# Transformer block with three attention branches, top-k indexing and routed experts

A Trainium2 kernel in Tile, and a series of changes to it. Each change is traced through the code, then its result is given.

The kernel normalises and projects 1024 tokens, builds split-precision queries and keys, runs attention for eight blocks of 128 queries, and then runs a router and 32 experts. In the attention loop each block in `ORDER` gives three stages: compressed plus full scores, window scores, and index-masked scores; while one stage's scores run, the previous stage's probability products run in `groups`. TensorE writes the scores to `s2` tiles and the transposed probabilities to `tr` tiles in PSUM, VectorE and ScalarE move them to `pg` and `pth` tiles in SBUF, and `av` adds the products into one PSUM bank that `out` copies to `oT`. For window stages with i >= 4 the first and the diagonal key block are folded into one 128-column block, and its product splits them again into four `pth` tiles. Tile derives waits from the tiles' accesses, and `behind` adds edges by hand: order only by default, a synchronised edge when `sync` is True.

## The inputs

The reference program's inputs, by name, type and shape:

~~~text
x: float32 [1, 1024, 1024]
positions: int32 [1, 1024]
norm_mix: float32 [1, 1024]
w_in: float32 [1, 1024, 4288]
pe_k: float32 [1, 32, 64]
w1_k: float32 [1, 2048, 128]
w2_k: float32 [1, 128, 64]
pe_v: float32 [1, 32, 64]
w1_v: float32 [1, 2048, 128]
w2_v: float32 [1, 128, 64]
w_br_a: float32 [1, 512, 1024]
w_br_b: float32 [1, 512, 1024]
w_out: float32 [1, 1024, 1024]
norm_ffn: float32 [1, 1024]
w_group: float32 [1, 1024, 4]
b_group: float32 [1, 4]
w_expert: float32 [1, 1024, 32]
b_expert: float32 [1, 32]
w_gate_up: float32 [1, 32, 1024, 512]
w_down: float32 [1, 32, 256, 1024]
norm_final: float32 [1024]
~~~

## The kernel

This version passes the check below. Parts that the changes do not touch are left out, as marked.

~~~python
import math
from contextlib import ExitStack
import numpy as np
import concourse.bass as bass
import concourse.tile as tile
from concourse import mybir
from concourse.masks import make_identity
F32 = mybir.dt.float32
F32R = mybir.dt.float32r
BF = mybir.dt.bfloat16
I32 = mybir.dt.int32
U32 = mybir.dt.uint32
AF = mybir.ActivationFunctionType
OP = mybir.AluOpType
AX = mybir.AxisListType
PSUM = bass.MemoryType.PSUM
DRAM = bass.MemoryType.DRAM
P = 128
S = 1024
D = 1024
NT = S // P
KD = D // P
EPS = 1e-6
NEG = -1e30
NCAU = -2e38
SENT = -3e38
TOPK = 256
NCOUNT = 7
NCM = 7
NH, NH2 = 2, 2
NX, NXN = 4, 3
RATE = (1, 2)
RK = 69
MSE = None
EV = (1, 0)
NPG = 18
NPT = 5
NB = 4
NCR = 10
NXG = 3
NL = 2
FMODE = "aaaaadad"
FSEQ = tuple(("ATCS".index(w[0]), int(w[1])) for w in "A0 A1 A2 T0 A3 C0 S0 T1 A4 A5 C1 S1 T2 A6 A7 C2 S2 T3 C3 S3".split())
PF = 3
LO = "dpppppp"
CP0 = 3
QND = range(8)
STO = 0
VAD = 1
FOLD = 1
NGT, NWR, NWH = 6, 2, 2
GE, WOC, WBE = "sp", 1, "sp"
DVN = (0, 1, 2)
HSP = 8
MST = 7
WHEN = (((1, 1, (0, 2)), (4, 2, (0, 1)), (5, 2, (0, 3)), (2, 1, (0, 7)), (3, 1, (1, 1)), (0, 0, (1, 5))),
        ((1, 1, (0, 2)), (4, 2, (0, 1)), (5, 2, (0, 3)), (2, 1, (0, 7)), (3, 1, (1, 1)), (0, 0, (1, 5)), (4, 1, (1, 7))))
END = ((2, 1), (5, 2), (3, 1), (4, 1), (5, 1))
NY = 2
NGH, NGL = 4, 3
NCL = 1
NCE = "pool"
GF = 4
ORDER = (2, 3, 7, 6, 5, 1, 4, 0)
HALVES = ((slice(0, 64), slice(64, 128)), (slice(64, 128), slice(0, 64)))
C_QA, C_KA, C_VA, C_QI, C_KI, C_WI = 0, 512, 576, 640, 896, 928
C_QB, C_KV, C_GB, C_GA, C_GTB, C_END = 936, 1448, 2216, 2240, 3264, 4288
TWO_PI_1, TWO_PI_2 = 6.25, 0.03125
_R = 2 * math.pi - 6.28125
TWO_PI_3 = float(np.float32(math.ldexp(round(math.ldexp(_R, 21)), -21)))
TWO_PI_4 = float(np.float32(_R - TWO_PI_3))
MAGIC = 1.5 * 2.0 ** 23
# ... lines 73 to 82 left out
def r32(ap):
    return ap.bitcast(F32R)
def f32(ap):
    return ap.bitcast(F32)
def emit(tc, A):
# ... lines 88 to 90 left out
    def mkpool(stack, name, bufs=1, **kw):
        return stack.enter_context(tc.tile_pool(name=name, bufs=bufs, **kw))
    dram = mkpool(es, "dram", space=DRAM)
    cst = mkpool(es, "cst", side="left")
    def rsqrt(pl, out, v, w=1, bufs=2):
        i = pl.tile([P, w], I32, name="rsq_i", bufs=bufs)
        z = pl.tile([P, w], F32, name="rsq_z", bufs=bufs)
        u = pl.tile([P, w], F32, name="rsq_u", bufs=bufs)
# ... lines 99 to 114 left out
    st2 = cst.tile([P, 6], F32, name="st2")
    dve.memset(st2, 0.0)
    act.activation(st2, st2, AF.Square)
    ident = cst.tile([P, P], F32, name="ident")
    make_identity(nc, ident)
    identr = cst.tile([P, P], F32R, name="identr")
    dve.tensor_copy(identr, ident)
    identb = cst.tile([P, P], BF, name="identb")
    dve.tensor_copy(identb, ident)
    def dtap(src, offset, ap):
        return bass.AP(tensor=src.tensor, offset=src.offset + offset, ap=ap)
    pm = ExitStack()
    small = mkpool(pm, "small", side="left")
    vA = small.tile([P, NT, 64], F32, name="vA")
    qiN = small.tile([P, NT, 8, 32], F32, name="qbias")
    gat = small.tile([P, NT, 24], F32, name="gat")
    st1 = small.tile([P, 6], F32, name="st1")
# ... lines 132 to 138 left out
    kist = scp.tile([P, S], F32R, name="kist")
    raw = scp.tile([P, NT, 32], F32, name="raw")
    hp = mkpool(p1, "hp", side="right")
    cos = hp.tile([P, NT, 32], F32, name="cos")
    sin = hp.tile([P, NT, 32], F32, name="sin")
    hTh = hp.tile([P, KD, S], F32R, name="hTh")
    hTl = hp.tile([P, KD, S], F32R, name="hTl")
    ps1 = mkpool(p1, "ps1", space=PSUM)
    W0 = 288
    def load_chunk(cols, eng):
        W = sum(n for _, n in cols)
        hi = wp.tile([P, KD, W0], F32R, name="wh", bufs=2)
        lo = wp.tile([P, KD, W0], F32R, name="wl", bufs=2)
        for k in range(0, KD, 2):
            raw = wp.tile([P, 2, W0], F32, name="wr", bufs=2)
# ... lines 154 to 169 left out
    def prefetch(n=1):
        if not coming and chunks:
            coming.append(load_chunk(*chunks.pop(0)))
            coming.append(0)
            coming.append(None)
        while n and coming and coming[1] < KD // 2:
            coming[1:] = [coming[1] + 1, next(coming[0])]
            n -= 1
    def next_chunk():
        prefetch(KD // 2)
        r = coming[2]
        coming.clear()
        return r
    def mm3(ps, lh, ll, rh, rl, first, last):
        pe.matmul(ps, lh, rh, start=first, stop=False)
        pe.matmul(ps, lh, rl, start=False, stop=False)
        pe.matmul(ps, ll, rh, start=False, stop=last)
    late = []
    later = [[], []]
    def flush():
        todo = later[0] + late + later[1]
        later[:] = [], []
        late.clear()
        for f in todo:
            f()
    def project(t, hi, lo, W):
        todo = later[0] + late
        later[:] = later[1], []
        late.clear()
        ps = project_(t, hi, lo, W)
        if t >= PF:
            prefetch()
        for f in todo:
            f()
        return ps
    def project_(t, hi, lo, W):
        ps = ps1.tile([P, 512], F32, name="pj", bufs=2)
        for k in range(KD):
            mm3(ps[:, :W], hTh[:, k, t * P:(t + 1) * P], hTl[:, k, t * P:(t + 1) * P],
                hi[:, k, :W], lo[:, k, :W], k == 0, k == KD - 1)
        return ps
    def rope(pl, out, src, t, H, half, eng=(nc.vector, nc.vector)):
# ... lines 212 to 215 left out
        a = pl.tile([P, H, 2, half], F32, name=f"ra{H}_{half}", bufs=1)
        b = pl.tile([P, H, 2, half], F32, name=f"rb{H}_{half}", bufs=1)
# ... lines 218 to 221 left out
    def list_part(pl, t, j, pos_, bufs=2):
        r = pl.tile([P, P], F32, name="rone", bufs=bufs)
        dve.tensor_scalar(r, iop, pos_, None, op0=OP.is_equal)
        g = pl.tile([P, 2, 32], F32, name="gone", bufs=bufs)
        dve.tensor_scalar(g[:, 0], asg[:, t, j], tid1[:, t:t + 1], None, op0=OP.mult)
        dve.tensor_scalar(g[:, 1], asg[:, t, j], wgt[:, t, j:j + 1], None, op0=OP.mult)
        return r, g
    def list_mm(ps, rg, first, last):
        pe.matmul(ps[:, :64], rg[0], rg[1].rearrange("p a b -> p (a b)"), start=first, stop=last)
    def make_list(pl, ps, nm, as_f32=False):
        e = pl.tile([P, 32], F32, name="le" + nm, bufs=1)
        dve.tensor_scalar(e, ps[:, 0:32], 0.5, None, op0=OP.is_lt)
        f = pl.tile([P, 32], F32, name="lf" + nm, bufs=1)
        dve.scalar_tensor_tensor(f, e, pad1, ps[:, 0:32], op0=OP.mult, op1=OP.add)
        w = pl.tile([P, 32], F32, name="lw" + nm, bufs=1)
# ... lines 237 to 240 left out
        i = pl.tile([P, 32], I32, name="li" + nm, bufs=1)
# ... lines 242 to 244 left out
    pc = ExitStack()
    cp = mkpool(pc, "cp", side="right", reuse_waits="tile")
    with ExitStack() as pa:
        xp = mkpool(pa, "xp", bufs=2, side="left")
        rt = mkpool(pa, "rt", side="left")
        gmix = rt.tile([P, D], F32, name="gmix")
        xts = []
        def load_x(t):
            xt = xp.tile([P, D], F32, name="xt", bufs=NX)
            sp.dma_start(xt, A["x"][0, t * P:(t + 1) * P, :])
            xts.append(xt)
# ... lines 256 to 260 left out
        T2 = [cp.tile([P, 2, S + 1], F32, name=f"T2{j}") for j in range(2)]
        def rope_tables():
            posi = rt.tile([NT, P], I32, name="posi")
            act.dma_start(posi, A["positions"].rearrange("o (t p) -> (o t) p", p=P))
            posf = rt.tile([NT, P], F32, name="posf")
            dve.tensor_copy(posf, posi)
            pps = ps1.tile([P, 512], F32, name="tr", bufs=2)
            pe.transpose(pps[:, :NT], posf, ident[:NT, :NT])
            pos = rt.tile([P, NT], F32, name="pos")
            dve.tensor_copy(pos, pps[:, :NT])
            inv = rt.tile([P, 32], F32, name="inv")
            act.dma_start(inv, dtap(A["inv_freq"], 0, [[0, P], [1, 32]]))
            ang = rt.tile([P, NT, 32], F32, name="ang")
            dve.tensor_tensor(ang, pos[:, :, None].to_broadcast([P, NT, 32]),
                              inv[:, None, :].to_broadcast([P, NT, 32]), op=OP.mult)
            kk = rt.tile([P, NT, 32], F32, name="kk")
# ... lines 277 to 281 left out
            PI = 3.1415925
# ... lines 283 to 291 left out
        ss = rt.tile([P, NT], F32, name="ss")
        rs = rt.tile([P, NT], F32, name="rs")
        for g in ((0,), (1,), (2, 3), (4, 5), (6, 7)):
            xgs = {}
            for t in g:
                if t >= 3:
                    load_x(t)
                jk = xp.tile([P, D], BF, name="jk", bufs=1)
                act.activation(jk, xts[t], AF.Square, accum_out=ss[:, t:t + 1])
                xgs[t] = xp.tile([P, D], F32, name="xg", bufs=NXN)
# ... lines 302 to 306 left out
            for t in g:
# ... lines 308 to 312 left out
                tr = ps1.tile([P, 1024], F32, name="s2", bufs=2)
# ... lines 314 to 324 left out
                kd = cp.tile([P, 2, 2, 64], F32, name="kvd", bufs=2)
                act.copy(kd.rearrange("p j h d -> p (j h d)"), ps[:, :256])
                def post(t=t, kd=kd):
                    c = t * P
                    at = (slice(1 + c, 1 + c + P), slice(c, c + P))
                    tr = ps1.tile([P, 512], F32, name="tr", bufs=2)
# ... lines 331 to 341 left out
    w1 = []
    w1p = mkpool(pc, "w1p", side="left", reuse_waits="tile")
    for j, nm in enumerate(("k", "v")):
        w1.append(w1p.tile([P, 16, P], F32, name=f"w1{nm}"))
        tc.keep_in_program_order(sp.dma_start(w1[j], dtap(A["w1_" + nm], 0, [[P, P], [P * P, 16], [1, P]])))
    w2 = cp.tile([P, 2, 64], F32, name="w2")
    w2d = cp.tile([P, 2, 64], F32, name="w2d")
    pen = cp.tile([16, 2, P], F32, name="pen")
    for j, nm in enumerate(("k", "v")):
        act.dma_start(w2[:, j], A["w2_" + nm][0])
        act.dma_start(pen[:, j], A["pe_" + nm][0].rearrange("(a b) d -> a (b d)", b=2))
    dve.tensor_copy(w2d, w2[:, 0:1, :].to_broadcast([P, 2, 64]))
    kc = small.tile([P, 2, 2, 64], F32R, name="kc")
    vc = small.tile([64, 2, 64], F32, name="vc")
    zs = {}
    onesf = cp.tile([P, 1], F32, name="onesf")
    dve.memset(onesf, 1.0)
    ZE = dve
    def compress_pe(j):
        tr = ps1.tile([P, 512], F32, name="tr", bufs=2)
        pe.transpose(tr[:, :16], pen[:, j], ident[:16, :16])
        peT = cp.tile([P, 16], F32, name="peT", bufs=2)
        dve.tensor_copy(peT, tr[:, :16])
        zw = cp.tile([P, P], F32, name="zw", bufs=2)
# ... lines 366 to 369 left out
    def compress_bias(j):
        zb_ = ps1.tile([P, 512], F32, name="tr", bufs=2)
        pe.matmul(zb_[:, :1], zs[j], onesf, start=True, stop=True)
        zbs = cp.tile([P, 1], F32, name="zbs", bufs=2)
        dve.tensor_copy(zbs, zb_[:, :1])
        zs[j] = zbs
    def compress_in(j):
        zp = ps1.tile([P, 512], F32, name="tr", bufs=2)
# ... lines 378 to 380 left out
        z = cp.tile([P, 2, 64], F32, name="z", bufs=2)
        dve.memset(z[:, :, 63:64], 0.0)
        sg = cp.tile([P, 2, 63], F32, name="zsg")
# ... lines 384 to 386 left out
    def compress_out(j):
        o2 = ps1.tile([P, 512], F32, name="tr", bufs=2)
        z = zs[j]
        if j == 0:
            pe.matmul(o2[:, :P], w2d.rearrange("p a b -> p (a b)"), z.rearrange("p a b -> p (a b)"), start=True, stop=True)
            o2v = o2[:, :P].rearrange("p (h n) -> p h n", h=2)
            act.activation(kc[:, 0], o2v, AF.Copy, scale=0.125)
            dve.scalar_tensor_tensor(kc[:, 1], o2v, 0.125, f32(kc[:, 0]), op0=OP.mult, op1=OP.subtract)
        else:
            for h in range(2):
                pe.matmul(o2[:64, h * 64:h * 64 + 64], z[:, h], w2[:, 1], start=True, stop=True)
            o2v = o2[:64, :P].rearrange("p (h n) -> p h n", h=2)
            act.copy(vc, o2v)
    kA = small.tile([P, 2, S], F32R, name="kA")
    with ExitStack() as pi:
        ip = mkpool(pi, "ip", bufs=2, side="left", reuse_waits="tile")
        hi, lo = next_chunk()
        kraw = ip.tile([P, NT, 32], F32, name="kraw", bufs=1)
        G = 4
        tb = [P, G, 2, 16]
        ra = ip.tile(tb, F32, name="rak", bufs=1)
        rb = ip.tile(tb, F32, name="rbk", bufs=1)
        def keys(g):
            ts_ = slice(g, g + G)
            src = kraw[:, ts_].rearrange("p t (a b) -> p t a b", a=2)
            out = ip.tile(tb, F32, name="qr")
# ... lines 413 to 416 left out
            ks = ip.tile([P, G, 2, 2, 32], F32R, name="ks")
# ... lines 418 to 422 left out
            def turn():
                tr = ps1.tile([P, 512], F32, name="tr", bufs=2)
                for t in range(G):
                    pe.transpose(r32(tr[:, t * P:(t + 1) * P]), ks[:, t].rearrange("p a b c -> p (a b c)"), identr)
                dve.tensor_copy(kist[:, g * P:(g + G) * P], tr)
# ... lines 428 to 449 left out
    def index_units(ip):
        def split(t):
            r = []
            for g in range(2):
                qs = ip.tile([P, 4, 2, 2, 32], F32R, name="qsi", bufs=2)
                qb_ = qiN[:, t, 4 * g:4 * g + 4, None, :].to_broadcast([P, 4, 2, 32])
                act.activation(qs[:, :, 0], qb_, AF.Copy)
                dve.tensor_tensor(qs[:, :, 1], qb_, f32(qs[:, :, 0]), op=OP.subtract)
                r.append(qs)
            return r
        def trans(qss):
            r = []
            for g, qs in enumerate(qss):
                qT = ip.tile([P, 4, P], F32R, name="qT", bufs=3)
                tr = ps1.tile([P, 512], F32, name="tr", bufs=2)
# ... lines 465 to 473 left out
        for t in range(2, NT):
# ... lines 475 to 477 left out
            for h in range(8):
                s2 = ps1.tile([P, 1024], F32, name="s2", bufs=2)
# ... lines 480 to 489 left out
                if h == 7:
                    jk = ip.tile([P, 1024], F32, name="jks", bufs=1)
# ... lines 492 to 500 left out
    qscr = dram.tile([3, NT, P, 8 * P], F32, name="qscr")
    gscr = dram.tile([16, P, S], F32, name="gscr")
    pix = ExitStack()
    scq = mkpool(pix, "scq", side="right", reuse_waits="tile")
    sc = scq.tile([P, 33 * P], F32, name="sc")
    with ExitStack() as pk:
        kq = mkpool(pk, "kq", bufs=2, side="right", reuse_waits="tile")
        kaN = kq.tile([P, NT, 2, 32], F32, name="kaN", bufs=1)
        pu = ExitStack()
        units = index_units(mkpool(pu, "ix", side="right", reuse_waits="tile"))
        def qstack(srcs, t, c):
            def post():
                n = len(srcs)
                tr = ps1.tile([P, 512], F32, name="tr", bufs=2)
# ... lines 515 to 519 left out
                for j, (br, _) in enumerate(srcs):
                    qTs = []
                    for x, (r, o) in enumerate(HALVES):
                        qTs.append(kq.tile([P, 2, P], F32R, name=f"qTs{x}"))
# ... lines 524 to 529 left out
        def kpost(kr, t):
            tr = ps1.tile([P, 512], F32, name="tr", bufs=2)
# ... lines 532 to 540 left out
        def kapost(ka, t):
            tr = ps1.tile([P, 512], F32, name="tr", bufs=2)
# ... lines 543 to 549 left out
        def roped(ps, t):
            qn = kq.tile([P, 4, 64], F32, name="qn", bufs=4)
            (dve.tensor_copy if t in QND else act.copy)(qn, ps[:, 0:256].rearrange("p (h d) -> p h d", h=4))
            qr = kq.tile([P, 4, 64], F32, name="qr", bufs=4)
            rope(kq, *(x.rearrange("p h (a b) -> p h a b", a=2) for x in (qr, qn)), t, 4, 32, (pool, pool, pool, pool))
            return qn, qr
        def step(t):
            for _ in range(RATE[t % 2]):
                next(units, None)
# ... lines 559 to 577 left out
        kB = [kp.tile([P, 2, 2, S], F32R, name=f"kB{x}") for x in range(2)]
        hi, lo = next_chunk()
        for t in range(NT):
            ps = project(t, hi, lo, 256)
            _, kr = roped(ps, t)
            if t % 4 == 0:
                ka = kq.tile([P, 4, 64], F32, name="ka")
                cs, sn = (x[:, t:t + 4, None].to_broadcast([P, 4, 2, 32]) for x in (cos, sin))
                ra, rb = (kq.tile([P, 4, 2, 32], F32, name=n, bufs=1) for n in ("ra4_32", "rb4_32"))
# ... lines 587 to 595 left out
    with ExitStack() as pk:
        kq = mkpool(pk, "gq", bufs=2, side="left", reuse_waits="tile")
        bias = small.tile([P, 33 * P], BF, name="qbias")
        tkc = small.tile([P, 3, 6], F32, name="tkc")
        act.dma_start(tkc, A["tk_const"].rearrange("p (a b) -> p a b", a=3))
        with ExitStack() as pt:
            kt = mkpool(pt, "kt", side="left")
            def sm(name, shape=(P, 6), dt=F32, bufs=1):
                return kt.tile(list(shape), dt, name=name, bufs=bufs)
# ... lines 605 to 622 left out
            def count():
                for t in range(2, NT):
                    n = (t + 1) * P
                    cj = kt.tile([P, S], BF, name="y", bufs=2)
                    dve.tensor_scalar(cj[:, :n], sc[:, soff[t]:soff[t] + n], th[:, t - 2:t - 1], None, op0=OP.is_ge,
                                      op1=OP.add, accum_out=cnt[:, t - 2:t - 1])
# ... lines 629 to 661 left out
            okp = ps1.tile([P, 512], F32, name="tr", bufs=2)
# ... lines 663 to 671 left out
            for t in range(2, NT):
                n = (t + 1) * P
                x_ = sc[:, soff[t]:soff[t] + n]
                y = kt.tile([P, S], F32, name="y", bufs=2)
# ... lines 676 to 687 left out
            with tc.If(fv > 0):
                for t in range(2, NT):
                    n = (t + 1) * P
                    y = kt.tile([P, S], F32, name="y", bufs=2)
# ... lines 692 to 697 left out
        for c in range(8):
            hi, lo = next_chunk()
            for m in range(2):
                for n in range(2):
                    ps = ps1.tile([P, 512], F32, name="pj", bufs=2)
# ... lines 703 to 706 left out
                    gt = kq.tile([P, 512], F32, name="gt")
# ... lines 708 to 711 left out
    vB = kp2.tile([P, NT, 4, 64], F32, name="vB")
# ... lines 713 to 721 left out
    oT = [otp.tile([P, 4, S], F32, name=f"oT{b}") for b in range(2)]
    with ExitStack() as pa:
        ap_ = mkpool(pa, "ap", side="left", reuse_waits="tile")
        ps2 = mkpool(pa, "ps2", space=PSUM, reuse_waits="tile")
        cmask = ap_.tile([P, NT, 64], BF, name="cmask")
        dve.memset(cmask, 0.0)
        pool.affine_select(cmask, cmask, pattern=[[P, NT], [-16, 64]], compare_op=OP.is_ge, fill=NEG, base=-31,
                           channel_multiplier=1)
        causal = ap_.tile([P, S], BF, name="causal")
# ... lines 731 to 733 left out
        window = ap_.tile([P, 5 * P], BF, name="window")
# ... lines 735 to 737 left out
        parts = ap_.tile([P, 2, P], BF, name="parts")
# ... lines 739 to 741 left out
        vrow = ap_.tile([P, 1], F32, name="vrow")
# ... lines 743 to 745 left out
        def evac(out, in_):
            ev[0] += 1
            if ev[0] % 2:
                act.activation(out, in_, AF.Copy)
            else:
                dve.tensor_copy(out, in_)
        CS = pool
        def flat(tr, n):
            ev[0] += 1
            h = ap_.tile([P, 512], F32, name="pth", bufs=NPT)
            return h[:n], (act.copy if EV[ev[0] % len(EV)] else dve.tensor_copy)(h[:n], tr[:n])
        def behind(i, j, sync=False):
            cl = mybir.DependencyClass
            tc.add_manual_dep(i.ins, j.ins.name, mybir.DependencyInfo(cl.Sync if sync else cl.NoSync, mybir.DependencyReason.DATA),
                              reason="side by side")
        row = []
        def av(av, v, pts, first, last):
            a = pe.matmul(av[:64, :], v(0), pts[0][0], start=first, stop=last)
            for j, sync in row:
                if j is not pts[0][1]:
                    behind(a, j, sync)
            b = pe.matmul(av[64:, :], v(1), pts[1][0], start=first, stop=last)
            behind(b, a)
            row[:] = [(b, False)]
        def place(h):
            return h // 4 * 4 + h % 2 * 2 + h % 4 // 2
        def load_q(br, i):
            q = ap_.tile([P, 8, P], F32R, name="q", bufs=4)
            pool.dma_start(q.rearrange("p a b -> p (a b)"), qscr[br, i])
            return q
        def stage(i, q, keys, j0, gate, masked, vidx, avf, first, last, win=False):
            n = (i - j0 + 1) * P
            fold = win and i >= 4 and FOLD
            n_ = n - P if fold else n
            pgs = {}
            st = {}
            def score(h):
                g, hh = divmod(h, 4)
                if hh == 0:
                    st[g] = (ap_.tile([P, 4], F32, name="nm", bufs=4), ap_.tile([P, 4], F32, name="sm_", bufs=4))
# ... lines 786 to 789 left out
                for x in range(2):
                    if n_ > 512 or x == 0:
                        pg = ap_.tile([P, S], F32, name="pg", bufs=NPG)
                    if n > 512 or x == 0:
                        s2 = ps2.tile([P, 1024], F32, name="s2", bufs=2)
                    o_ = 512 * x if n <= 512 else 0
                    p0 = 512 * x if n_ <= 512 else 0
                    pgs[h + x] = pg[:, p0:p0 + n_]
                    s2s.append(s2[:, 512 - cut + o_:])
                cs = [(c, w_) for c, w_ in ((0, min(n, cut)), (cut, n - cut)) if w_ > 0]
                mm = None
                for x in range(2):
                    for c, w_ in cs:
                        mm_, mm = mm, pe.matmul(s2s[x][:, c:c + w_], q()[:, place(h + x)], kk[:, 0, j0 * P + c:j0 * P + c + w_], start=True, stop=False)
                        if mm_:
                            behind(mm, mm_)
                for c, w_ in cs:
                    for x in range(2):
                        r = slice(64 * x, 64 * x + 64)
                        mm_, mm = mm, pe.matmul(s2s[x][:, c:c + w_], q()[r, place(h + x)], kk[r, 1, j0 * P + c:j0 * P + c + w_], start=False, stop=True)
                        behind(mm, mm_)
                mask = bias[:, soff[i]:soff[i] + n] if masked else window if win and i >= 4 else causal[:, S - n:]
                if fold:
                    fr = ap_.tile([P, 2, P], F32, name="fr", bufs=1)
                    nf = ap_.tile([P, 2], F32, name="nf", bufs=2)
                    for x in range(2):
                        y = hh + x
                        dve.tensor_tensor_reduce(fr[:, x], s2s[x][:, :P], mask[:, :P], -1.0, 3e38, op0=OP.add, op1=OP.min, accum_out=nf[:, x:x + 1])
                        dve.tensor_tensor_reduce(pgs[h + x], s2s[x][:, P:n], mask[:, P:], -1.0, 3e38, op0=OP.add, op1=OP.min, accum_out=nm[:, y:y + 1])
                        dg = pgs[h + x][:, n_ - P:]
                        dve.tensor_tensor(dg, dg, fr[:, x], op=OP.min)
                    dve.tensor_tensor(nm[:, hh:hh + 2], nm[:, hh:hh + 2], nf, op=OP.min)
                for x in range(2):
                    pg, y = pgs[h + x], hh + x
                    if not fold:
                        dve.tensor_tensor_reduce(pg, s2s[x][:, :n], mask, -1.0, 3e38, op0=OP.add, op1=OP.min, accum_out=nm[:, y:y + 1])
# ... lines 826 to 833 left out
            def product(j):
                pts = []
                both = fold and j == i
                def transposes():
                    c = n_ - (i - j + 1) * P
                    for g in range(2):
                        tr = ps2.tile([P, 512], F32, name="tr", bufs=3)
                        for hh in range(4):
                            pe.transpose(tr[:, hh * P:(hh + 1) * P], pgs[4 * g + hh][:, c:c + P], ident)
                        if both:
                            for x in range(2):
                                h = ap_.tile([P, 512], F32, name="pth", bufs=NPT)
                                pts.append((h, dve.tensor_tensor(
                                    h.rearrange("p (a q) -> p a q", a=4), tr.rearrange("p (a q) -> p a q", a=4),
                                    parts[:, x:x + 1].to_broadcast([P, 4, P]), op=OP.mult)))
                        else:
                            pts.append(flat(tr, P))
                def matmuls():
                    if both:
                        av(avf(), lambda g: vidx(g, j0), pts[1::2], False, False)
                        av(avf(), lambda g: vidx(g, j), pts[::2], False, last)
                    else:
                        av(avf(), lambda g: vidx(g, j), pts, first and j == j0, last and j == i)
                return transposes, matmuls, pts
            return ([lambda h=h: score(h) for h in range(0, 8, 2)], [product(j) for j in range(j0 + (1 if fold else 0), i + 1)])
        def cmp_stage(i, q, avf):
            bc = [P, 8, 64]
            r = {}
            def score():
                s2 = ps2.tile([P, 1024], F32, name="s2", bufs=2)
                sv = s2.rearrange("p (h x n) -> p h x n", h=8, x=2)
                for h in range(8):
                    pe.matmul(sv[:, h], q()[:, place(h)], kc[:, :, h // 4], start=h % 4 == 0, stop=False, skip_group_check=True)
                for g in range(0, 8, 4):
                    pe.matmul(sv[:, g:g + 4, 0], identb, cmask[:, i:i + 1, :].to_broadcast([P, 4, 64]),
                              start=False, stop=True, skip_group_check=True)
                pc = r["pc"] = ap_.tile([P, 8, 64], F32, name="pc", bufs=2)
                mx = ap_.tile([P, 8], F32, name="mx", bufs=2)
                act.activation(pc, sv[:, :, 1], AF.Copy)
                dve.tensor_tensor(pc, sv[:, :, 0], pc, op=OP.add)
                dve.tensor_reduce(mx, pc, axis=AX.X, op=OP.max)
                CS.tensor_tensor(pc, pc, mx[:, :, None].to_broadcast(bc), op=OP.subtract)
                act.activation(pc, pc, AF.Exp)
                dve.tensor_reduce(mx, pc, axis=AX.X, op=OP.add)
                dve.reciprocal(mx, mx)
                dve.tensor_tensor(mx, mx, gat[:, i, 0:8], op=OP.mult)
                if i == 0:
                    dve.tensor_scalar(mx, mx, vrow, None, op0=OP.mult)
                pool.tensor_tensor(pc, pc, mx[:, :, None].to_broadcast(bc), op=OP.mult)
            pts = []
            def transposes():
                for g in range(2):
                    tr = ps2.tile([P, 512], F32, name="tr", bufs=3)
                    for hh in range(4):
                        pe.transpose(tr[:64, hh * P:(hh + 1) * P], r["pc"][:, 4 * g + hh], ident)
                    pts.append(flat(tr, 64))
            def matmuls():
                av(avf(), lambda g: vc[:, g], pts, True, False)
            return [score], [(transposes, matmuls, pts)]
        class once:
            def __init__(self, f):
                self.f, self.v = f, None
            def __call__(self):
                if self.v is None:
                    self.v = self.f()
                return self.v
        def out(b, i, avf):
            act.activation(oT[b][:, :, i * P:(i + 1) * P], avf().rearrange("p (h q) -> p h q", h=4), AF.Copy)
        stages = []
        for i in ORDER:
            qn, qr, qa = (once(lambda br=br, i=i: load_q(br, i)) for br in (2, 1, 0))
            avB, avA = (once(lambda: ps2.tile([P, 512], F32, name="av", bufs=1)) for _ in range(2))
            s1, t1 = cmp_stage(i, qn, avB)
            s2_, t2 = stage(i, qr, lambda h: kB[h // 4][:, 0], 0, 1, False, lambda g, j: vB[:, j, g, :], avB, False, False)
            stages.append(((qn, qr), s1 + s2_, t1 + t2, None, 0))
            s3, t3 = stage(i, qr, lambda h: kB[h // 4][:, 1], max(0, i - 4), 2, False, lambda g, j: vB[:, j, 2 + g, :], avB,
                           False, True, win=True)
            stages.append(((), s3, t3, lambda i=i, a=avB: out(1, i, a), int(i >= 4 and FOLD)))
            s4, t4 = stage(i, qa, lambda h: kA, 0, None, i >= 2, lambda g, j: vA[:, j, :], avA, True, True)
            stages.append(((qa,), s4, t4, lambda i=i, a=avA: out(0, i, a), 0))
        prev, fin, wide = [], None, 0
        stages.append(((), [], [], None, 0))
        for x, (_, su, tu, f, w_) in enumerate(stages):
            for nx in stages[x:x + 2]:
                for q in nx[0]:
                    q()
            n_ = len(prev) - wide
            groups = [prev[:n_][k:k + 2] for k in range(0, n_, 2)] + [prev[n_:]] * wide
            ns, ng = len(su), len(groups)
            m = max(ns, ng)
            a = b = 0
            for k in range(m):
                group = []
                if (k + 1) * ng // m > b:
                    group = groups[b]
                    b += 1
                for u in group:
                    u[0]()
                while a < (k + 1) * ns // m:
                    su[a]()
                    a += 1
                row[:] = [(p[1], True) for u in group for p in u[2]]
                for u in group:
                    u[1]()
            if fin:
                fin()
            prev, fin, wide = tu, f, w_
    pm.close()
    acc = dram.tile([S, D], F32, name="acc")
    h2s = dram.tile([S, D], F32, name="h2s")
    rp = mkpool(es, "rp", side="left")
    NE = 32
    iop = rp.tile([P, P], F32, name="iop")
    pool.iota(iop, pattern=[[1, P]], base=0, channel_multiplier=0, allow_small_or_imprecise_dtypes=True)
    ioe = iop[:, :NE]
    iog = rp.tile([P, NE], F32, name="iog")
    pool.iota(iog, pattern=[[1, 4], [0, 8]], base=0, channel_multiplier=0, allow_small_or_imprecise_dtypes=True)
    tid1 = rp.tile([P, NT], F32, name="tid1")
    pool.iota(tid1, pattern=[[P, NT]], base=1, channel_multiplier=1, allow_small_or_imprecise_dtypes=True)
    pad1 = rp.tile([P, 1], F32, name="pad1")
    pool.iota(pad1, pattern=[[0, 1]], base=S + 1, channel_multiplier=1, allow_small_or_imprecise_dtypes=True)
    onesb = rp.tile([P, P], BF, name="onesb")
    dve.memset(onesb, 1.0)
    before = rp.tile([P, P], BF, name="before")
    pool.affine_select(before, onesb, pattern=[[1, P]], compare_op=OP.is_gt, fill=0.0, base=0, channel_multiplier=-1)
    asg = rp.tile([P, NT, 2, NE], F32, name="asg")
    wgt = rp.tile([P, NT, 2], F32, name="wgt")
    posn = rp.tile([P, NT, 2], F32, name="posn")
    tsum = rp.tile([P, NE], BF, name="tsum")
# ... lines 963 to 965 left out
    mT = [[ck.tile([P, KD, P], F32R, name="ck") for x in "hl"] for t in range(NT)]
    psm = mkpool(pmg, "psm", space=PSUM, reuse_waits="tile")
    with ExitStack() as pw:
        wb = mkpool(pw, "wb", bufs=2, side="left", reuse_waits="tile")
        oTh = [wb.tile([P, 4, S], F32R, name=f"oTh{b}", bufs=1) for b in range(2)]
        oTl = [wb.tile([P, 4, S], F32R, name=f"oTl{b}", bufs=1) for b in range(2)]
        def load_br(c, bs=(0, 1)):
            r = []
            for b in bs:
                src = A["w_br_a" if b == 0 else "w_br_b"]
                wraw = wb.tile([P, 4, P], F32, name="wraw", bufs=NWR)
                for hf in range(2):
                    dict(sp=sp, act=act, pool=pool)[WBE].dma_start(wraw[64 * hf:64 * hf + 64], dtap(src, 256 * D * hf + P * c, [[D, 64], [64 * D, 4], [1, P]]))
                wh = wb.tile([P, 4, P], F32R, name=f"wh{b}", bufs=NWH)
                wl = wb.tile([P, 4, P], F32R, name=f"wl{b}", bufs=NWH)
# ... lines 981 to 1000 left out
        def split_places(pl):
            r = [[pl.tile([P, 512], F32R, name=f"wo{n}{k}{x}", bufs=1) for k in range(4) for x in "hl"] for n in range(2)]
            return [[r[n][2 * k:2 * k + 2] for n in range(2)] for k in range(4)]
        def load_wo(pl, whs):
            k = len(wos)
            wraw = wo1.tile([P, D], F32, name="h2T", bufs=NH) if k < 6 else pl.tile([P, D], F32, name="h2", bufs=NH2)
# ... lines 1007 to 1014 left out
        for c in range(8):
# ... lines 1016 to 1019 left out
            for n in (1, 0):
                ns = slice(n * 512, (n + 1) * 512)
                ts = []
                for b in range(2):
                    wh, wl = whl[b]
                    gt = wb.tile([P, 512], F32, name="gt2", bufs=NGT)
                    dict(sp=sp, act=act, pool=pool)[GE].dma_start(gt, gscr[8 * b + c, :, ns])
                    ps = psm.tile([P, 512], F32, name="ps", bufs=3)
# ... lines 1028 to 1042 left out
    lists = psm.tile([P, 2 * NE], F32, name="lists")
    def load_chunk_to(w, e, c, eng=sp):
        if c < 4:
            src = A["w_gate_up"][0, e] if isinstance(e, int) else A["w_gate_up"][0, bass.ds(e, 1)].rearrange("o r n -> (o r) n")
            eng.dma_start(w, src[2 * c * P:(2 * c + 2) * P, :].rearrange("(k p) n -> p k n", p=P))
        else:
            src = A["w_down"][0, e] if isinstance(e, int) else A["w_down"][0, bass.ds(e, 1)].rearrange("o r n -> (o r) n")
            eng.dma_start(w.rearrange("p a n -> p (a n)"), src[(c - 4) * P:(c - 3) * P, :])
        return w
    def load_ahead(n, eng=sp):
        for _ in range(n):
            e, c = divmod(len(ahead), 6)
            if e < NE:
                pl, nm = rings[nchunk[0] % len(rings)]
                nchunk[0] += 1
                ahead.append(load_chunk_to(pl.tile([P, 2, 512], F32, name=nm), e, c, eng))
    with ExitStack() as pw:
# ... lines 1060 to 1063 left out
        wr = wo.tile([P, KD, 64], F32, name="wr", bufs=1)
# ... lines 1065 to 1067 left out
        br = wo.tile([P, 36], F32, name="br", bufs=1)
        sp.dma_start(br[:, 0:4], dtap(A["b_group"], 0, [[0, P], [1, 4]]))
        sp.dma_start(br[:, 4:36], dtap(A["b_expert"], 0, [[0, P], [1, 32]]))
        gffn = wo.tile([P, D], F32, name="gffn", bufs=1)
        sp.dma_start(gffn, dtap(A["norm_ffn"], 0, [[0, P], [1, D]]))
        gT = wo.tile([P, KD, 1], F32, name="gT", bufs=1)
        sp.dma_start(gT, dtap(A["norm_ffn"], 0, [[1, P], [P, KD], [1, 1]]))
        pool.tensor_tensor(wr, wr, gT.to_broadcast([P, KD, 64]), op=OP.mult)
        both = wo.tile([P, 36], F32, name="both", bufs=1)
        pool.tensor_tensor(both, ident[:, 0:36], ident[:, 64:100], op=OP.add)
        def square(t, xt, n):
            if n == 0:
                S1[t] = wo.tile([P, 2], F32, name="s1")
                H2[t] = wo.tile([P, D], F32, name="h2", bufs=NH2)
            ns = slice(n * 512, (n + 1) * 512)
            act.activation(H2[t][:, ns], xt[:, ns], AF.Square, accum_out=S1[t][:, n:n + 1])
        def normed(t, xt):
# ... lines 1085 to 1090 left out
            r1 = R1[t] = wo.tile([P, 1], F32, name="r1")
# ... lines 1092 to 1100 left out
        def flip_x(t, xt, b):
            if b == 0:
                XT[t] = wo1.tile([P, D], F32, name="h2T", bufs=NH).rearrange("p (k n) -> p k n", k=KD)
            tr = psm.tile([P, 512], F32, name="tr", bufs=2)
            for k in range(4):
                pe.transpose(tr[:, k * P:(k + 1) * P], xt[:, (4 * b + k) * P:(4 * b + k + 1) * P], ident)
            (dve.tensor_copy if b else act.copy)(XT[t][:, 4 * b:4 * b + 4].rearrange("p a b -> p (a b)"), tr)
        def router_mm(t):
            h2T = XT[t]
            lp = psm.tile([P, 512], F32, name="lp")
            for k in range(KD):
                g = k % 2
                pe.matmul(lp[64 * g:64 * g + 64, :P], wr[:, k], h2T[:, k], start=k < 2, stop=k >= KD - 2)
            ls = wo.tile([P, P], F32, name="ls", bufs=1)
            act.copy(ls, lp[:, :P])
            LS[t] = ls, lp[:, P:]
        def router(t):
            (ls, lp), r1 = LS[t], R1[t]
            pe.matmul(lp[:, :36], ls, both, start=True, stop=True)
            lg = wo.tile([P, 40], F32, name="lg")
# ... lines 1121 to 1123 left out
            m8 = wo.tile([P, 8], F32, name="m8r")
            ix = wo.tile([P, 8], U32, name="ix")
            gi = wo.tile([P, 1], F32, name="gi")
# ... lines 1127 to 1129 left out
            el = wo.tile([P, NE], F32, name="el")
            dve.tensor_scalar(el, iog, gi, SENT, op0=OP.not_equal, op1=OP.mult)
            dve.tensor_tensor(el, el, lg[:, 8:40], op=OP.add)
            v8 = wo.tile([P, 8], F32, name="v8")
            iv = wo.tile([P, 8], U32, name="iv")
            ie = wo.tile([P, 2], F32, name="ie")
# ... lines 1136 to 1138 left out
            tt = wo.tile([P, NE], BF, name="tt")
# ... lines 1140 to 1142 left out
            ng = wo.tile([P, 2], F32, name="ng")
            dve.tensor_scalar(ng[:, 0:1], m8[:, 0:1], -1.0, None, op0=OP.mult)
            dve.tensor_scalar(ng[:, 1:2], v8[:, 0:1], -1.0, None, op0=OP.mult)
            eg = wo.tile([P, 4], F32, name="eg")
            gs = wo.tile([P, 2], F32, name="gs")
            act.activation(eg, lg[:, 0:4], AF.Exp, bias=ng[:, 0:1], accum_out=gs[:, 0:1])
            d2 = wo.tile([P, 2], F32, name="d2")
# ... lines 1150 to 1154 left out
        def places(t, tt):
            pp = psm.tile([P, 512], F32, name="pp")
# ... lines 1157 to 1160 left out
            for j in range(2):
                jn = wo.tile([P, NE], F32, name="jn")
# ... lines 1163 to 1166 left out
        def enlist(t, r):
            for j in range(2):
                list_mm(lists, r[j], t == 0 and j == 0, t == NT - 1 and j == 1)
        X2, XT, LS, TT, RR, S1, R1, H2 = ({} for _ in range(8))
        def step_flip0(t):
            flip_x(t, X2[t], 0)
        def step_flip1(t):
            flip_x(t, X2[t], 1)
        def step_route(t):
            TT[t] = router(t)
        def step_place(t):
            RR[t] = places(t, TT[t])
        def step_list(t):
            enlist(t, RR[t])
        STEPS = (step_flip0, step_flip1, router_mm, step_route, step_place, step_list)
        last = ExitStack()
        for t in range(NT):
# ... lines 1184 to 1187 left out
            xt = X2[t] = wo.tile([P, D], F32, name="xt2")
            sp.dma_start(xt, A["x"][0, ts_, :])
            for n in range(2):
                ps = psm.tile([P, 512], F32, name="ps", bufs=3)
# ... lines 1192 to 1208 left out
        cp_ = psm.tile([P, 512], F32, name="pp")
        pe.matmul(cp_[:, :NE], onesb, tsum, start=True, stop=True)
        cmx = rp.tile([P, 1], F32, name="cmx")
        dve.tensor_reduce(cmx, cp_[:, :NE], axis=AX.X, op=OP.max)
        nrf = rp.tile([P, 1], F32, name="nrf")
        nri = rp.tile([P, 1], I32, name="nri")
# ... lines 1215 to 1218 left out
    with ExitStack() as pf:
# ... lines 1220 to 1225 left out
        for i in range(NXG):
            xg = ft.tile([P, D], F32, name=f"xg{i}", bufs=1)
            pool.memset(xg, 0.0)
            xgs.append(xg)
        def gather(xg, idx):
            pool.indirect_dma_start(out=xg, out_offset=None, in_=h2s[:],
                                    in_offset=bass.IndirectOffsetOnAxis(ap=idx, axis=0),
                                    bounds_check=S - 1, oob_is_err=False)
        def turn(xg):
            xh = ft.tile([P, KD, P], F32R, name="xh")
            xl = ft.tile([P, KD, P], F32R, name="xl")
            for b in range(2):
                tr = psf.tile([P, 512], F32, name="tr", bufs=2)
# ... lines 1239 to 1244 left out
        def split(w):
            gh = ft.tile([P, 2, 512], F32R, name="gh", bufs=NGH)
            gl = ft.tile([P, 2, 512], F32R, name="gl", bufs=NGL)
            act.activation(gh, w, AF.Copy)
            dve.tensor_tensor(gl, w, f32(gh), op=OP.subtract)
            return gh, gl
        def up(xT, gu, between=lambda c: None):
            xh, xl = xT
            u = psf.tile([P, 512], F32, name="u", bufs=2)
# ... lines 1254 to 1258 left out
            sg = ft.tile([P, 256], F32, name="sg")
# ... lines 1260 to 1262 left out
        def flip(sg):
            tr = psf.tile([P, 512], F32, name="at", bufs=2)
            for k in range(2):
                pe.transpose(tr[:, k * P:(k + 1) * P], sg[:, k * P:(k + 1) * P], ident)
            aT = ft.tile([P, 2, P], F32, name="aT")
            act.activation(aT, tr[:, :256].rearrange("p (a b) -> p a b", a=2), AF.Copy)
            return aT
        def down(aT, dn, w):
            y = ft.tile([P, D], F32, name="y", bufs=NY)
            for n in range(2):
                yp = psf.tile([P, 512], F32, name="yp", bufs=2)
# ... lines 1274 to 1281 left out
        def spread(y, idx):
            pool.indirect_dma_start(out=acc[:], out_offset=bass.IndirectOffsetOnAxis(ap=idx, axis=0),
                                    in_=y, in_offset=None, compute_op=OP.add,
                                    bounds_check=S - 1, oob_is_err=False)
        def rounds():
            xg = xgs[0]
            nr = nc.values_load(nri[0:1, 0:1], min_val=0, max_val=NT - 1)
            roff = ft.tile([P, 1], F32, name="roff", bufs=1)
            dve.memset(roff, 0.0)
            ecnt = ft.tile([P, 1], F32, name="ecnt", bufs=1)
            with tc.For_i(0, nr, 1):
                for e_, (yh, yl) in kept.items():
                    y = ft.tile([P, D], F32, name="y", bufs=NY)
# ... lines 1295 to 1300 left out
                lst = psf.tile([P, 512], F32, name="u", bufs=2)
                for t in range(NT):
                    for j in range(2):
                        pr = ft.tile([P, 1], F32, name="pr")
# ... lines 1305 to 1307 left out
                with tc.For_i(0, NE, 1) as e:
                    W = []
                    for c in range(6):
                        w = load_chunk_to(ft.tile([P, 2, 512], F32, name="y", bufs=NY), e, c)
                        W.append(split(w) if c < 4 else w)
                    oh_ = ft.tile([P, NE], F32, name="oh_")
                    dve.tensor_scalar(oh_, ioe, ecnt, None, op0=OP.is_equal)
                    jn = ft.tile([P, NE], F32, name="jn2")
                    xi = ft.tile([P, 1], F32, name="xi")
                    xw = ft.tile([P, 1], F32, name="xw")
                    dve.scalar_tensor_tensor(jn, ridx, 1.0, oh_, op0=OP.mult, op1=OP.mult, accum_out=xi)
                    dve.scalar_tensor_tensor(jn, rwt, 1.0, oh_, op0=OP.mult, op1=OP.mult, accum_out=xw)
                    xii = ft.tile([P, 1], I32, name="xii")
# ... lines 1321 to 1325 left out
        def big(name, dt=F32):
            return ck.tile([P, D], dt, name="ck")
        def load_acc():
            xts = [big("x") for _ in range(NT)]
            for t in range(NT):
                sp.dma_start(xts[t], acc[t * P:(t + 1) * P, :])
            return xts
        def final(xts, add=None):
            pin = tc.keep_in_program_order
            s1s, r1s = {}, {}
            def sums(t):
                b = t // 2
                if t % 2 == 0:
                    s1s[b] = ft.tile([P, 2], F32, name="s1f", bufs=4)
                if add:
                    add(t, xts[t])
                jk = ft.tile([P, D], F32, name="y", bufs=NY)
# ... lines 1343 to 1345 left out
            def root(b):
                s1 = s1s[b]
                q = r1s[b] = ft.tile([P, 2], F32, name="rs_q", bufs=4)
                pin(dve.tensor_scalar(s1, s1, 1.0 / D, EPS, op0=OP.mult, op1=OP.add))
                pin(act.activation(q, s1, AF.Sqrt))
            def factors(b):
                s1, q = s1s[b], r1s[b]
                z = ft.tile([P, 2], F32, name="rs_z", bufs=4)
                pin(dve.reciprocal(q, q))
                pin(dve.tensor_tensor(z, q, q, op=OP.mult))
                pin(dve.tensor_tensor(z, z, s1, op=OP.mult))
                pin(dve.tensor_scalar(z, z, -0.5, 1.5, op0=OP.mult, op1=OP.add))
                pin(dve.tensor_tensor(q, z, q, op=OP.mult))
# ... lines 1359 to 1371 left out
        def keep():
# ... lines 1373 to 1375 left out
            for n in range(2):
                yp = psf.tile([P, 512], F32, name="yp", bufs=2)
# ... lines 1378 to 1382 left out
        def finish():
            xts = load_acc()
            flip_late()
            sq = ft.tile([P, 1], F32, name="sq")
            tc.keep_in_program_order(act.activation(sq, pad1, AF.Sqrt))
            keep()
            def add(t, xt):
                for n in range(2):
                    ns = slice(n * 512, (n + 1) * 512)
                    ps = psf.tile([P, 512], F32, name=("u", "tr")[n], bufs=2)
                    ys = [(sels[e], y) for e, yy in kept.items() for y in yy]
                    for k, (sel, y) in enumerate(ys):
                        pe.matmul(ps, sel[:, t * P:(t + 1) * P], y[:, ns], start=k == 0, stop=k == len(ys) - 1)
                    tc.keep_in_program_order(dve.tensor_tensor(xt[:, ns], ps, xt[:, ns], op=OP.add))
# ... lines 1397 to 1407 left out
        def flip_late():
            if late_[1]:
                late_[2] = flip(late_[1][1])
        def down_late():
            if late_[1]:
                e, _, dn = late_[1]
                if e >= NE - NL:
                    keep()
                else:
                    spread(down(late_[2], dn, lwt[:, col[e]]), lidx[:, col[e]])
        def turn_next(e):
            late_[0] = turn(xgs[e % NXG])
            if e + NXG < NE:
                gather(xgs[e % NXG], lidx[:, col[e + NXG]])
# ... lines 1422 to 1433 left out
        for e in range(NE):
            load_ahead(6)
            if e == NE - GF:
# ... lines 1437 to 1440 left out
                for n in range(2):
                    gp = psf.tile([P, 512], F32, name="at", bufs=2)
# ... lines 1443 to 1446 left out
                for e_ in range(NE - NL, NE):
                    sels[e_] = big("sel", F32R)
                    lf = ft.tile([P, 1], F32, name="lf")
# ... lines 1450 to 1455 left out
_INS = ["x", "positions", "norm_mix", "w_in", "pe_k", "w1_k", "w2_k", "pe_v", "w1_v", "w2_v", "w_br_a", "w_br_b",
        "w_out", "norm_ffn", "w_group", "b_group", "w_expert", "b_expert", "w_gate_up", "w_down", "norm_final"]
def kernel(**inputs):
# ... lines 1459 to 1464 left out
    A = {n: nc.dram_tensor(f"in_{n}", a.shape, mybir.dt.from_np(a.dtype), kind="ExternalInput").ap()
         for n, a in arrays.items()}
    A["out"] = nc.dram_tensor("out_0", (1, S, D), F32, kind="ExternalOutput").ap()
# ... lines 1468 to 1472 left out
~~~

## The check

Each version is built for the chip and then run in the instruction-level simulator with its race detector on. The run must end, and the outputs must be finite and agree with the reference within bounds. A version can fail by a data race (a PSUM bank conflict among them), a semaphore race, a deadlock, NaN or inf, wrong values, a read of memory that it has not written, or a refusal by the build. The simulator fills memory that was never written with NaN and refuses most reads of bytes that still belong to an earlier tile. Tile gives a tile its slot at its first write; tiles of one tag take their slots in the order in which the code first writes them, while other ready work may be reordered; a deadlock over slots is found when the kernel is built.

## Change 1, to the kernel above

~~~diff
--- before.py
+++ after.py
@@ -34,7 +34,7 @@
 MSE = None
 EV = (1, 0)
 NPG = 18
-NPT = 5
+NPT = 4
 NB = 4
 NCR = 10
 NXG = 3
@@ -917,8 +917,7 @@
             for nx in stages[x:x + 2]:
                 for q in nx[0]:
                     q()
-            n_ = len(prev) - wide
-            groups = [prev[:n_][k:k + 2] for k in range(0, n_, 2)] + [prev[n_:]] * wide
+            groups = [prev[k:k + 2] for k in range(0, len(prev), 2)]
             ns, ng = len(su), len(groups)
             m = max(ns, ng)
             a = b = 0
@@ -937,7 +936,7 @@
                     u[1]()
             if fin:
                 fin()
-            prev, fin, wide = tu, f, w_
+            prev, fin = tu, f
     pm.close()
     acc = dram.tile([S, D], F32, name="acc")
     h2s = dram.tile([S, D], F32, name="h2s")
~~~

The change lowers `NPT` from 5 to 4 and pairs all products in `groups`, so the folded `both` product no longer gets a group of its own. Two things are to be checked: whether `groups` still runs each product of `prev` once and in order, and whether all `pth` tiles of a group can be written before the first `av` matmul, which `row` ties to those writes, frees a slot.

`groups` takes `prev[k:k + 2]` for k = 0, 2, 4 and so on, and the test `(k + 1) * ng // m > b` starts at most one group per step until all `ng` have run. `w_` stays in the loop target and is simply not read. Each product runs once and in order.

For the window stage of i = 7, `j0` is 3 and the products are j = 4 to 7, so the groups are (4, 5) and (6, 7). A plain product writes two `pth` tiles through `flat`; j = 7 has `both` set and writes two for each `g`, four in all. The second group therefore writes six tiles before any `u[1]()`, with `bufs=NPT` at 4.

`row` holds all six writes with `sync` True, and product 6's matmul `a` is tied to five of them. So `a` waits for the fifth write, and that write waits for a slot. The four slots hold product 6's pair and product 7's first pair. Their readers are `a`, its `b` through `behind(b, a)`, and later `av` calls behind that `b`. No slot comes free, and the circle is closed.

Verdict: it deadlocks.

Result: the version deadlocked.

~~~text
DeadlockException: Deadlock detected!
Tile pth_7133 (needed by I-7134, InstTensorTensor from kernel.py::846) is waiting for a slot of tag 'pth' (without tag= or offset=, a tile's tag is its name) of pool 'ap' (bufs=4); all of that tag's slots are held by pth_7110, pth_7117, pth_7124, pth_7126.
Tile q_7995 (needed by I-7996, InstDMACopy from kernel.py::774) is waiting for a slot of tag 'q' (without tag= or offset=, a tile's tag is its name) of pool 'ap' (bufs=4); all of that tag's slots are held by q_7014, q_7395, q_7628, q_7630.
Tile tr_7201 (needed by I-7202, InstMatmult from kernel.py::842) is waiting for a slot of tag 'tr' (without tag= or offset=, a tile's tag is its name) of pool 'ps2' (bufs=3); all of that tag's slots are held by tr_7128, tr_7187, tr_7194.
[cut]
~~~

## Change 2, to the kernel above

~~~diff
--- before.py
+++ after.py
@@ -803,11 +803,13 @@
                         mm_, mm = mm, pe.matmul(s2s[x][:, c:c + w_], q()[:, place(h + x)], kk[:, 0, j0 * P + c:j0 * P + c + w_], start=True, stop=False)
                         if mm_:
                             behind(mm, mm_)
+                short = n <= 640
                 for c, w_ in cs:
                     for x in range(2):
-                        r = slice(64 * x, 64 * x + 64)
+                        r = slice(0, P) if short else slice(64 * x, 64 * x + 64)
                         mm_, mm = mm, pe.matmul(s2s[x][:, c:c + w_], q()[r, place(h + x)], kk[r, 1, j0 * P + c:j0 * P + c + w_], start=False, stop=True)
-                        behind(mm, mm_)
+                        if not short:
+                            behind(mm, mm_)
                 mask = bias[:, soff[i]:soff[i] + n] if masked else window if win and i >= 4 else causal[:, S - n:]
                 if fold:
                     fr = ap_.tile([P, 2, P], F32, name="fr", bufs=1)
~~~

For `n <= 640` the second pass of score matmuls contracts all 128 rows of `q` and `kk[:, 1]` instead of one 64-row half, and its `behind` edges are dropped. Two things are to be checked: whether both halves of `kk[:, 1]` hold the values that the matching halves of `q` need, and whether each second-pass matmul still follows the `start=True` matmul on its columns of `s2`.

In the kernel x = 0 reads `kk[0:64, 1]` and x = 1 reads `kk[64:128, 1]`, and both heads of a pair use one `kk`. Each half serves the same keys as the second plane, so both halves are written and carry the same term. `cmp_stage` already contracts all 128 rows of such a `q` with `kc[:, 1]`, the remainder left by `op1=OP.subtract`: the rows of `q` stack two addends of the query. Contracting both with `kk[:, 1]` adds the missing product with the key's remainder, which completes the score.

The first pass writes every piece `s2s[x][:, c:c + w_]` with `start=True`; the second writes the same columns with `start=False`. These are overlapping writes to one tile, so Tile keeps their order without `behind`. The Trainium skill's page "TensorE: Matmul & The Clock Gate" states that matmuls start and complete in program order. Matmuls over all 128 rows are not split into row tiles, so dropping the edges sets no two row tiles side by side. Second-pass matmuls on different pieces touch disjoint columns and may come in any order; `512 - cut + o_` lays the cut on a multiple of 512 F32 columns, so each piece has a bank of its own and no start clears another piece's written bits.

Verdict: it passes the check.

Result: the version passed the check.

## Change 3, on top of change 2

~~~diff
--- before.py
+++ after.py
@@ -352,7 +352,7 @@
         act.dma_start(pen[:, j], A["pe_" + nm][0].rearrange("(a b) d -> a (b d)", b=2))
     dve.tensor_copy(w2d, w2[:, 0:1, :].to_broadcast([P, 2, 64]))
     kc = small.tile([P, 2, 2, 64], F32R, name="kc")
-    vc = small.tile([64, 2, 64], F32, name="vc")
+    vc = small.tile([P, 2, 64], F32, name="vc")
     zs = {}
     onesf = cp.tile([P, 1], F32, name="onesf")
     dve.memset(onesf, 1.0)
@@ -393,9 +393,11 @@
             act.activation(kc[:, 0], o2v, AF.Copy, scale=0.125)
             dve.scalar_tensor_tensor(kc[:, 1], o2v, 0.125, f32(kc[:, 0]), op0=OP.mult, op1=OP.subtract)
         else:
+            zd = cp.tile([P, 2, 2, 64], F32, name="zd")
+            dve.tensor_copy(zd, z[:, :, None, :].to_broadcast([P, 2, 2, 64]))
             for h in range(2):
-                pe.matmul(o2[:64, h * 64:h * 64 + 64], z[:, h], w2[:, 1], start=True, stop=True)
-            o2v = o2[:64, :P].rearrange("p (h n) -> p h n", h=2)
+                pe.matmul(o2[:, h * 64:h * 64 + 64], zd[:, h].rearrange("p a b -> p (a b)"), w2[:, 1], start=True, stop=True)
+            o2v = o2[:, :P].rearrange("p (h n) -> p h n", h=2)
             act.copy(vc, o2v)
     kA = small.tile([P, 2, S], F32R, name="kA")
     with ExitStack() as pi:
@@ -803,7 +805,7 @@
                         mm_, mm = mm, pe.matmul(s2s[x][:, c:c + w_], q()[:, place(h + x)], kk[:, 0, j0 * P + c:j0 * P + c + w_], start=True, stop=False)
                         if mm_:
                             behind(mm, mm_)
-                short = n <= 640
+                short = n <= 768
                 for c, w_ in cs:
                     for x in range(2):
                         r = slice(0, P) if short else slice(64 * x, 64 * x + 64)
@@ -884,13 +886,24 @@
                 pool.tensor_tensor(pc, pc, mx[:, :, None].to_broadcast(bc), op=OP.mult)
             pts = []
             def transposes():
-                for g in range(2):
-                    tr = ps2.tile([P, 512], F32, name="tr", bufs=3)
-                    for hh in range(4):
-                        pe.transpose(tr[:64, hh * P:(hh + 1) * P], r["pc"][:, 4 * g + hh], ident)
-                    pts.append(flat(tr, 64))
+                tr = ps2.tile([P, 512], F32, name="tr", bufs=3)
+                for j in range(4):
+                    pe.transpose(tr[:, j * P:(j + 1) * P], r["pc"][:, 2 * j:2 * j + 2].rearrange("p a b -> p (a b)"), ident)
+                pts.append(flat(tr, P))
             def matmuls():
-                av(avf(), lambda g: vc[:, g], pts, True, False)
+                pt = pts[0][0].rearrange("p (g a q) -> p g a q", g=2, a=2)
+                mm = None
+                for x, g in ((0, 0), (1, 1), (0, 1), (1, 0)):
+                    r_, c_ = slice(64 * x, 64 * x + 64), slice(64 * g, 64 * g + 64)
+                    o = avf()[c_].rearrange("p (a b q) -> p b a q", a=2, b=2)[:, x]
+                    mm_, mm = mm, pe.matmul(o, vc[r_, g], pt[r_, g], start=(x, g) in ((0, 0), (1, 1)), stop=False, skip_group_check=True)
+                    if mm_:
+                        behind(mm, mm_)
+                    else:
+                        for j, sync in row:
+                            if j is not pts[0][1]:
+                                behind(mm, j, sync)
+                row[:] = [(mm, False)]
             return [score], [(transposes, matmuls, pts)]
         class once:
             def __init__(self, f):
~~~

The change raises the `short` bound to 768, duplicates `vc` onto 128 partitions through `zd`, and computes the compressed product with four transposes and four 64-row matmuls. Two things are to be checked: whether the four matmuls overwrite every piece of `avf()` once and leave it open to the group-checked sums of `av`, and whether the halves of `vc` and `pt` meet the right heads.

Matmuls (0, 0) and (1, 1) have `start=True` and clear the written bits of the bank on partitions 0-63 and 64-127. `[:, x]` selects column blocks x and x + 2, so (0, 1) and (1, 0) find clear bits and overwrite. Each piece is written once.

Block j of `pt` holds head 2j on rows 0-63 and 2j + 1 on rows 64-127. With j = 2g + a, half x is head 4g + 2a + x and goes to block 2a + x, its place. `zd` makes both halves of `vc` equal, so the heads match.

What decides is concurrency. (1, 1) takes its operands from partitions 64-127 and (0, 1) from 0-63: different row tiles. Both write partitions 64-127 of `avf()`, whose 512 F32 columns are one bank. `behind(mm, mm_)` leaves `sync` False, which fixes issue order and adds no wait. The Trainium skill's page "PSUM — Partial Sum Buffer" says that writes from different row tiles of one tiling mode to one bank and quadrant raise a collision, and that a different address in the same bank and quadrant still collides. Each streams 256 columns, so these two race.

Verdict: it fails with a data race.

Result: the version failed with a data race.

~~~text
PsumBankConflict: PSUM bank conflict (core 0): PE WRITE(av_6035) and the earlier PE WRITE(av_6035) both use PSUM bank 7, partitions 64-95, and nothing orders them: the earlier instruction is PE instruction #2755 and engine PE is only synchronized with PE instructions through #2746. PSUM collision: two Tensor Engine matmuls from different row tiles (stationary operands at SBUF partitions 64 and 0, tiling mode 64x64) write the same PSUM bank quadrant (partitions 64-127 and 64-127) without ordering. The PE array runs different row tiles of one tiling mode concurrently; on trn2 this is NRT error 1004 (PSUM_COLLISION) at 4 or more fp32 columns per matmul and silently wrong sums at 1-2 columns. Order the two with a semaphore wait, or put them on different banks. (neuron-cc's scheduler fences such pairs, in a pass concourse does not run; Tile serializes the accesses to each PSUM bank.)
[cut]
~~~

## Change 4, to the kernel above

~~~diff
--- before.py
+++ after.py
@@ -352,7 +352,7 @@
         act.dma_start(pen[:, j], A["pe_" + nm][0].rearrange("(a b) d -> a (b d)", b=2))
     dve.tensor_copy(w2d, w2[:, 0:1, :].to_broadcast([P, 2, 64]))
     kc = small.tile([P, 2, 2, 64], F32R, name="kc")
-    vc = small.tile([64, 2, 64], F32, name="vc")
+    vc = small.tile([P, 2, 64], F32, name="vc")
     zs = {}
     onesf = cp.tile([P, 1], F32, name="onesf")
     dve.memset(onesf, 1.0)
@@ -393,9 +393,11 @@
             act.activation(kc[:, 0], o2v, AF.Copy, scale=0.125)
             dve.scalar_tensor_tensor(kc[:, 1], o2v, 0.125, f32(kc[:, 0]), op0=OP.mult, op1=OP.subtract)
         else:
+            zd = cp.tile([P, 2, 2, 64], F32, name="zd")
+            dve.tensor_copy(zd, z[:, :, None, :].to_broadcast([P, 2, 2, 64]))
             for h in range(2):
-                pe.matmul(o2[:64, h * 64:h * 64 + 64], z[:, h], w2[:, 1], start=True, stop=True)
-            o2v = o2[:64, :P].rearrange("p (h n) -> p h n", h=2)
+                pe.matmul(o2[:, h * 64:h * 64 + 64], zd[:, h].rearrange("p a b -> p (a b)"), w2[:, 1], start=True, stop=True)
+            o2v = o2[:, :P].rearrange("p (h n) -> p h n", h=2)
             act.copy(vc, o2v)
     kA = small.tile([P, 2, S], F32R, name="kA")
     with ExitStack() as pi:
@@ -882,13 +884,24 @@
                 pool.tensor_tensor(pc, pc, mx[:, :, None].to_broadcast(bc), op=OP.mult)
             pts = []
             def transposes():
-                for g in range(2):
-                    tr = ps2.tile([P, 512], F32, name="tr", bufs=3)
-                    for hh in range(4):
-                        pe.transpose(tr[:64, hh * P:(hh + 1) * P], r["pc"][:, 4 * g + hh], ident)
-                    pts.append(flat(tr, 64))
+                tr = ps2.tile([P, 512], F32, name="tr", bufs=3)
+                for j in range(4):
+                    pe.transpose(tr[:, j * P:(j + 1) * P], r["pc"][:, 2 * j:2 * j + 2].rearrange("p a b -> p (a b)"), ident)
+                pts.append(flat(tr, P))
             def matmuls():
-                av(avf(), lambda g: vc[:, g], pts, True, False)
+                pt = pts[0][0].rearrange("p (g a q) -> p g a q", g=2, a=2)
+                mm = None
+                for x, g in ((0, 0), (1, 1), (0, 1), (1, 0)):
+                    r_, c_ = slice(64 * x, 64 * x + 64), slice(64 * g, 64 * g + 64)
+                    o = avf()[c_].rearrange("p (a b q) -> p b a q", a=2, b=2)[:, x]
+                    mm_, mm = mm, pe.matmul(o, vc[r_, g], pt[r_, g], start=(x, g) in ((0, 0), (1, 1)), stop=False, skip_group_check=True)
+                    if mm_:
+                        behind(mm, mm_)
+                    else:
+                        for j, sync in row:
+                            if j is not pts[0][1]:
+                                behind(mm, j, sync)
+                row[:] = [(mm, False)]
             return [score], [(transposes, matmuls, pts)]
         class once:
             def __init__(self, f):
~~~

The change duplicates `vc` onto 128 partitions through `zd`, transposes the compressed scores two heads at a time, and replaces the `av` call in `cmp_stage` with four 64-row matmuls. Two things are to be checked: whether the halves of `vc` and `pt` meet the right heads, and whether the two `start=True` matmuls let all four pieces of `avf()` be overwritten and then extended by group-checked `av` matmuls.

`zd` repeats `z` along 128 stationary columns, so `o2` and `vc` hold the same 64 rows twice. A transpose of `2 * j:2 * j + 2` puts head 2j on rows 0-63 and head 2j + 1 on rows 64-127 of block j. In `pt` j is 2g + a, so half x carries head 4g + 2a + x, and the view `[:, x]` stores it in block 2a + x. The halves meet the right heads.

The starts of (0, 0) and (1, 1) clear the bank's written bits on partitions 0-63 and 64-127. (0, 1) and (1, 0) then hit clear bits in other columns and overwrite.

That result needs the writes kept apart. (0, 0) and (1, 1) use different quadrants. (1, 1) and then (0, 1) both write partitions 64-127 of the single `av` bank, with operands at rows 64-127 and rows 0-63. Two row tiles thus write one bank and quadrant at 256 columns each, unordered: a PSUM collision on the chip as well.

Verdict: it fails with a data race.

Result: the version failed with a data race.

~~~text
PsumBankConflict: PSUM bank conflict (core 0): PE WRITE(av_6035) and the earlier PE WRITE(av_6035) both use PSUM bank 7, partitions 64-95, and nothing orders them: the earlier instruction is PE instruction #2743 and engine PE is only synchronized with PE instructions through #2729. PSUM collision: two Tensor Engine matmuls from different row tiles (stationary operands at SBUF partitions 64 and 0, tiling mode 64x64) write the same PSUM bank quadrant (partitions 64-127 and 64-127) without ordering. The PE array runs different row tiles of one tiling mode concurrently; on trn2 this is NRT error 1004 (PSUM_COLLISION) at 4 or more fp32 columns per matmul and silently wrong sums at 1-2 columns. Order the two with a semaphore wait, or put them on different banks. (neuron-cc's scheduler fences such pairs, in a pass concourse does not run; Tile serializes the accesses to each PSUM bank.)
[cut]
~~~
